# A change to a kernel

A Trainium2 kernel in raw Bass. Each change is traced through the code before it is run; then its result is given, and at the end why.

## The inputs

From the reference program:

~~~python
D_MODEL = 1024
BATCH = 1
SEQ = 512
DEPTH = 1
GLA_HEADS = 4
GLA_DK = 128
GLA_DV = 128
GLA_RANK = 16
GLA_TAU = 16.0
GLA_CHUNK = 64
CONV_CH = D_MODEL // 2
CONV_K = 3
SWA_Q_HEADS = 8
SWA_KV_HEADS = 2
SWA_HEAD_DIM = 64
SWA_WINDOW = 128
D_FF = 2816
FFN_CONV_K = 3
N_BRANCH = 3
EPS = 1e-6
MIX_SIZES = (
    GLA_HEADS * GLA_DK,
    GLA_HEADS * GLA_DK,
    GLA_HEADS * GLA_DV,
    GLA_HEADS * GLA_DV,
    GLA_RANK,
    CONV_CH,
    CONV_CH,
    CONV_CH,
    SWA_Q_HEADS * SWA_HEAD_DIM,
    SWA_KV_HEADS * SWA_HEAD_DIM,
    SWA_KV_HEADS * SWA_HEAD_DIM,
    N_BRANCH * D_MODEL,
)
D_IN_TOTAL = sum(MIX_SIZES)
N_META = 16
D_MIX = 2 * D_MODEL
HG_WIDTH = D_MIX // 2
HG_DK = 128
HG_HEADS = HG_WIDTH // 128
HG_DV = HG_WIDTH // HG_HEADS
HG_KEY = HG_HEADS * HG_DK
HG_CHUNK = 16
M2_WIDTH = D_MIX - HG_WIDTH
M2_HEADDIM = 64
M2_HEADS = M2_WIDTH // M2_HEADDIM
M2_STATE = 128
M2_GROUPS = 2
M2_HPG = M2_HEADS // M2_GROUPS
M2_GN = M2_GROUPS * M2_STATE
M2_CONV = 4
def setup_inputs(seed=0):
    out = dict(first_inputs(seed))
    for name, value in second_inputs(seed + 1).items():
        if name != "x":
            out[name + "_2"] = value
    return out
def setup_inputs(seed=0):
    import zlib
    import numpy as np
    out = dict(_drawn_inputs(seed))
    spreads = {}
    factors = {'gla_b_alpha': 8.0,
     'gla_norm_g': 7.108,
     'swa_sinks': 8.0,
     'g_ffn': 3.373,
     'hg_lb_logits_2': 8.0,
     'hg_norm_w_2': 3.248,
     'm2_conv_b_2': 3.42,
     'm2_d_2': 2.761,
     'ffn_conv_b_2': 4.798}
    for name, (base, spread) in spreads.items():
        noise = np.random.default_rng([zlib.crc32(name.encode()), seed]).standard_normal(out[name].shape)
        drawn = base * np.exp(spread * noise) if base else spread * noise
        out[name] = jnp.asarray(drawn.astype(out[name].dtype))
    for name, factor in factors.items():
        out[name] = (out[name] * factor).astype(out[name].dtype)
    return out
~~~

## The kernel

This version passes the check below. Parts that the changes do not touch are left out, as marked.

~~~python
from contextlib import ExitStack
import numpy as np
import concourse.bass as bass
from concourse import mybir
ALU = mybir.AluOpType
ACT = mybir.ActivationFunctionType
AXX = mybir.AxisListType.X
F32 = mybir.dt.float32
F32R = mybir.dt.float32r
I32 = mybir.dt.int32
P = 128
D = 1024
KD = D // P
SEQ = 512
META = 16
T2 = META + SEQ
BLK = 128
NBLK = SEQ // BLK
BANK = 512
EPS = 1e-6
GLA_H, GLA_C, GLA_RANK, GLA_TAU = 4, 64, 16, 16.0
SWA_G, SWA_T, SWA_HD, SWA_W = 2, 4, 64, 128
# ... lines 23 to 26 left out
M2_T, M2_H, M2_G, M2_P = 8, 16, 2, 64
# ... lines 28 to 30 left out
PER = 8
RAW = 3
SPL = 3
AHEAD = SPL - 1
def plan():
    groups = []
    def full(kind, n, matrix, col, op="u", k=KD, k0=0):
        groups.append((kind, n, [(matrix, k0 + i, col, op, i) for i in range(k)]))
# ... lines 39 to 47 left out
    full("sk", 0, "w_in", o["sk"])
    full("sv", 0, "w_in", o["sv"])
    for t in range(SWA_T):
        full("sq", t, "w_in", (o["sq"] + t * SWA_HD, o["sq"] + (t + SWA_T) * SWA_HD))
    for t in range(CONV_T):
        for name in ("cc", "cx", "cb"):
            full(name, t, "w_in", o[name] + t * P)
    for m in range(KD):
        for br, matrix in enumerate(("w_gla_o", "w_conv_o", "w_swa_o")):
            full("gate", (m, br), "w_in", o["gates"] + br * D + m * P)
            full("y", (m, br), matrix, m * P, "y%d" % br, 4)
    for m in range(KD):
        full("wo", m, "w_o", m * P, "m")
    for j in range(FT):
        full("up", (j, 0), "w_up", j * P)
        full("up", (j, 1), "w_up", FF + j * P)
    for m in range(KD):
        full("down", m, "w_down", m * P, "a", FT)
    first2 = len(groups)
    hq, hf, hi, hg, mz, mx, mb, mc, dt = 0, 1024, 2048, 3072, 4096, 5120, 6144, 6400, 6656
    for h in range(HG_H):
        full("hf", h, "w_in_2", hf + h * P)
        full("hq", h, "w_in_2", hq + h * P)
        full("hi", h, "w_in_2", hi + h * P)
        full("hg", h, "w_in_2", hg + h * P)
    full("dt", 0, "w_in_2", dt)
    for g in range(M2_G):
        full("mb", g, "w_in_2", mb + g * P)
    for g in range(M2_G):
        full("mc", g, "w_in_2", mc + g * P)
# ... lines 78 to 85 stand in the diff
        full("up2", (j, 0), "ffn_w_up_2", j * P)
        full("up2", (j, 1), "ffn_w_up_2", FF + j * P)
    for m in range(KD):
        full("down2", m, "ffn_w_down_2", m * P, "a", FT)
    return groups, first2
GROUPS, FIRST2 = plan()
NG = len(GROUPS)
FIRST_UNIT = [0]
for _g in GROUPS:
    FIRST_UNIT.append(FIRST_UNIT[-1] + len(_g[2]))
UNITS = [u for g in GROUPS for u in g[2]]
SLABS = -(-len(UNITS) // PER)
GROUP_OF = {(k, i): n for n, (k, i, _) in enumerate(GROUPS)}
ENDS = sorted({FIRST_UNIT[g + 1] - 1 for g in range(NG)}
              | {min(PER * (s + 1), len(UNITS)) - 1 for s in range(SLABS)})
END_NO = {u: n + 1 for n, u in enumerate(ENDS)}
def group_end(g):
    return END_NO[FIRST_UNIT[g + 1] - 1]
def slab_end(s):
    return END_NO[min(PER * (s + 1), len(UNITS)) - 1]
# ... lines 106 to 108 left out
TURN = []
_used = [0] * (SLOTS1 + SLOTS2)
for _n in range(NG):
    TURN.append(_used[slot_of(_n)])
    _used[slot_of(_n)] += 1
LAST1 = [max(n for n in range(FIRST2) if slot_of(n) == s) for s in range(SLOTS1)]
def columns(g):
    kind = GROUPS[g][0]
    if g < FIRST2 or kind == "down2":
        return META, T2
    return (USED, T2) if kind in ("oh", "om", "up2") else (0, T2)
def base_of(g):
    n = columns(g)[1] - columns(g)[0]
    if g < FIRST2:
        return slot_of(g) * BANK
    first = 2 * BANK * (slot_of(g) - SLOTS1)
# ... lines 125 to 131 stand in the diff
                  ("m2convb", 12), ("dt_bias", 1), ("a_log", 1), ("m2d", 8), ("m2norm", 8), ("norm2", 8), ("g_final", 8),
                  ("fconv2", 6 * FT), ("fconvb2", 2 * FT), ("final", 8), ("eps", 1)):
    PCOL[_name] = NPAR
    NPAR += _n
def schedule():
    after = {g: [] for g in range(NG)}
    def put(kind, idx, *what):
        after[GROUP_OF[(kind, idx)]].extend(what)
    for n, names, heads, tail in (
        (0, ("gq", "gk", "gv", "gr"), GLA_H, (("sk", 0), ("sv", 0), ("sq", 0), ("sq", 1))),
        (GLA_H, ("hf", "hq", "hi", "hg"), HG_H, (("dt", 0), ("mb", 0), ("mb", 1), ("mc", 0))),
    ):
        for h in range(heads):
            at = [(k, h + 1) for k in names] if h + 1 < heads else tail
            put(names[3], h, ("prep", n + h))
            nxt = [(k, h + 2) for k in names] if h + 2 < heads else tail if h + 2 == heads else (
                ("sq", 2) if n == 0 else ("mc", 1),)
# ... lines 149 to 152 left out
            for stage, where in zip("abcd", at):
                put(*where, ("head_" + stage, n + h))
    for g in after:
        after[g].sort(key=lambda s: s[0] == "prep")
    put("sq", 3, ("swa_v", 0))
    fill = [(n, t) for t in range(CONV_T) for n in ("cc", "cx", "cb")]
    stages = [(s, 2 * b + g) for b in range(NBLK) for g in range(SWA_G) for s in ("swa_a", "swa_b", "swa_c")]
    for n, st in enumerate(stages):
        put(*fill[min(n // 2, len(fill) - 1)], st)
    for kind, which in (("wo", "g_ffn"), ("down", "norm1"), ("om", "norm2"), ("down2", "final")):
        for k in range(KD):
            put(kind, k, ("square", (which, k)))
        put(kind, KD - 1, ("norm", which))
    put("down", KD - 1, ("bounds", 0))
    put("hf", 0, ("second_start", 0))
    put("hq", 0, ("second_start", 1))
    put("mx", 0, ("ssm_dt", 0), ("ssm_bc", 0))
# ... lines 170 to 185 stand in the diff
        steps.extend(after[g])
    return steps
STEPS = schedule()
NORMS = ["g_mix", "g_ffn", "norm1", "norm2", "final"]
TILE_NO = {}
for _kind, _i in STEPS:
# ... lines 192 to 194 left out
    if _kind == "ssm_norm":
        _new = [("v2", 4 * _i + t) for t in range(4)]
    if _kind == "group":
# ... lines 198 to 203 left out
BOTH = ("gr", "hg", "hf", "hq", "up", "up2", "mx", "mb", "mc", "mz")
PART_NO = {g: n + 1 for n, g in enumerate(g for g in range(NG) if GROUPS[g][0] in BOTH)}
def m2_channel(kind, i):
    return i + {"mx": 0, "mb": M2_T, "mc": M2_T + M2_G}[kind]
def norm_columns(which):
    return {"norm2": (USED, T2)}.get(which, (META, T2))
def program(nc, weights, xT, metaT, params, consts, cmask, w_alpha, outT):
    with ExitStack() as ctx:
# ... lines 212 to 215 left out
        ps = ctx.enter_context(nc.psum_tensor("ps", [P, 8, BANK], F32))
        pf = ps[:].rearrange("p b n -> p (b n)")
# ... lines 218 to 225 left out
        ones = sb("ones", [P, P])
# ... lines 227 to 229 left out
        full = sb("full", [P, 2, T2])
# ... lines 231 to 235 left out
        def pc(name, i=0, rows=P):
            return par[0:rows, PCOL[name] + i:PCOL[name] + i + 1]
        def carve(arena):
            at = [0]
            def take(*shape, at_=None):
                n = int(np.prod(shape))
                a = at[0] if at_ is None else at_
                at[0] = max(at[0], a + n)
                v = arena[:, a:a + n]
                if len(shape) == 2:
                    v = v.rearrange("p (a b) -> p a b", b=shape[1])
                if len(shape) == 3:
                    v = v.rearrange("p (a b c) -> p a b c", b=shape[1], c=shape[2])
                return v
            return take, at
        s1 = ExitStack()
        y_hi = sb("y_hi", [P, 12, SEQ], F32R, s1)
        y_lo = sb("y_lo", [P, 12, SEQ], F32R, s1)
        s1a = ExitStack()
        arena1 = sb("arena1", [P, 27 * SEQ + 64], F32, s1a)
        s1a.close()
        m_hi = sb("m_hi", [P, KD, SEQ], F32R, s1)
        m_lo = sb("m_lo", [P, KD, SEQ], F32R, s1)
        mrg = sb("mrg", [P, 5, SEQ], F32, s1)
        s1.close()
        s2 = ExitStack()
        a_hi = sb("a_hi", [P, FT, SEQ], F32R, s2)
        a_lo = sb("a_lo", [P, FT, SEQ], F32R, s2)
        ffn = sb("ffn", [P, 7, SEQ], F32, s2)
        s2.close()
# ... lines 266 to 272 stand in the diff
        ge = take(4, SEQ)
        gt1, gt2, gcum = take(SEQ), take(SEQ), take(SEQ)
        g_qE, g_kE = take(SEQ), take(SEQ)
        g_kZ, g_qZ = take(NBLK, BLK), take(NBLK, BLK)
        g_kL, g_qB = take(NBLK, 64), take(NBLK, 64)
        qf1, kf1, vf1 = take(SEQ), take(SEQ), take(SEQ)
        g_attn, g_ktok, g_vtok, g_state = (take(NBLK, BLK) for _ in range(4))
        g_o, g_osq, g_or = take(SEQ), take(SEQ), take(SEQ)
        g_gate = take(2, SEQ)
        ga_sb, wal = take(SEQ), take(GLA_H * P)
        g_D, negb = take(NBLK), take(GLA_H)
        off = {"ge": 0, "gt1": 4 * SEQ, "gt2": 5 * SEQ, "gcum": 6 * SEQ, "qE": 7 * SEQ, "kZ": 9 * SEQ,
               "kL": 11 * SEQ, "qf": 12 * SEQ, "kf": 13 * SEQ, "attn": 15 * SEQ, "o": 19 * SEQ}
        s_q = take(SWA_T, SEQ, at_=off["ge"])
        s_k, s_vf = take(SEQ, at_=off["gt1"]), take(SEQ, at_=off["gt2"])
        s_vtok = take(NBLK, P, at_=off["gcum"])
        s_L = take(SWA_T, 256, at_=off["qE"])
        s_P = take(SWA_T, 256, at_=off["kZ"])
        s_PT = take(SWA_T, 2, BLK, at_=off["attn"])
        s_small = take(8, SWA_T, at_=off["kL"])
        c_c = take(SEQ, at_=off["qf"])
        c_u = take(SEQ + 2, at_=off["kf"])
        c_y, c_a = take(SEQ, at_=off["o"]), take(SEQ, at_=off["o"] + SEQ)
        take, at = carve(arena2[:, :])
# ... lines 297 to 313 left out
        m_bc = take(4, T2, at_=0)
        dt_t, ac_t, sp1, sp2 = (take(T2, at_=(4 + i) * T2) for i in range(4))
        cv = take(2, T2, at_=8 * T2)
        m_cols = take(2, NBLK, M2_H, at_=10 * T2)
        m_colm = take(2, M2_H, at_=10 * T2 + 2 * NBLK * M2_H)
        m_a = take(1, at_=10 * T2 + 2 * NBLK * M2_H + 2 * M2_H)
        m_al = take(2, NBLK, at_=10 * T2 + 2 * NBLK * M2_H + 2 * M2_H + 8)
        m_dte = take(2, NBLK, at_=10 * T2 + 2 * NBLK * M2_H + 2 * M2_H + 24)
        m_dec = take(2, NBLK, at_=10 * T2 + 2 * NBLK * M2_H + 2 * M2_H + 32)
        m_dtm = take(2, at_=10 * T2 + 2 * NBLK * M2_H + 2 * M2_H + 40)
        o2 = 12 * T2
        m_y = take(M2_T, T2, at_=o2)
        o2 += M2_T * T2
        m_bt = take(2, NBLK, P, at_=o2)
        m_btm = take(2, P, at_=o2 + 8 * P)
        m_cb = take(2, NBLK, BLK, at_=o2 + 10 * P)
        m_cbm = take(2, META, at_=o2 + 18 * P)
        o2 += 18 * P + 2 * META
        m_x = take(2, T2, at_=o2)
        o2 += 2 * T2
        m_er = take(2, T2, at_=o2)
        o2 += 2 * T2
# ... lines 336 to 344 stand in the diff
        x_in = [sem(f"x_in{i}") for i in range(KD // 2)]
        w_in = [sem(f"w_in{i}") for i in range(RAW)]
        w_hi_ok, w_lo_ok, unit_end = sem("w_hi_ok"), sem("w_lo_ok"), sem("unit_end")
        acc_free = [sem(f"acc_free{i}") for i in range(SLOTS1 + SLOTS2)]
        dve_chain, act_chain, zeroed = sem("dve_chain"), sem("act_chain"), sem("zeroed")
# ... lines 350 to 355 left out
        act_part, silu_ok, f_ok = sem("act_part"), sem("silu_ok"), sem("f_ok")
        negb_ok, lbd_ok, lbe_ok, lb_ok = sem("negb_ok"), sem("lbd_ok"), sem("lbe_ok"), sem("lb_ok")
        pa_ok, sp_ok, cum_ok, exp_ok, ready = (sem(x) for x in ("pa_ok", "sp_ok", "cum_ok", "exp_ok", "ready"))
        st_a, st_b, st_c, st_d = sem("st_a"), sem("st_b"), sem("st_c"), sem("st_d")
        attn_ok, tok_ok, state_ok, o_ok, r_ok = (sem(x) for x in ("attn_ok", "tok_ok", "state_ok", "o_ok", "r_ok"))
        sw_s, sw_m, sw_e, sw_p, sw_t, sw_pt, sw_o = (sem(f"swa_{x}") for x in
                                                     ("scores", "max", "exp", "prob", "turned", "probT", "out"))
# ... lines 363 to 369 stand in the diff
            return pf[0:rows, base_of(g):base_of(g) + c1 - c0]
        def product_done(eng, g):
            eng.wait_ge(unit_end, group_end(g))
        def evacuated(eng, g):
            eng.wait_ge(acc_free[slot_of(g)], TURN[g] + 1)
        def sums(which):
            c0, c1 = norm_columns(which)
            first = 7 * BANK if c1 - c0 <= BANK else 7 * BANK - (c1 - c0) // 2
            return first, c1 - c0
        def residual_ready(eng, which, k):
            if which == "g_mix":
                eng.wait_ge(x_in[k // 2], 16)
            else:
                evacuated(eng, GROUP_OF[({"g_ffn": "wo", "norm1": "down", "norm2": "om", "final": "down2"}[which], k)])
# ... lines 384 to 386 left out
        def _(sp):
# ... lines 388 to 391 left out
            for s in range(SLABS):
                if s >= RAW:
                    sp.wait_ge(w_lo_ok, s - RAW + 1)
                n = min(PER, len(UNITS) - PER * s) * UNIT
# ... lines 396 to 400 left out
                    sp.dma_start(h_res[:, :, 0:META], metaT.rearrange("(k p) t -> p k t", p=P)).then_inc(meta_in, 16)
            out_v = outT.rearrange("(k p) t -> p k t", p=P)
            for k in range(KD):
                sp.wait_ge(out_ok, k + 1)
                sp.dma_start(out_v[:, k, :], h_res[:, k, META:T2]).then_inc(out_done, 16)
# ... lines 406 to 416 stand in the diff
                return nc.tensor.matmul(out, lhsT, rhs, start=start, stop=stop)
            def turn(out, x):
                k = x.shape[0]
                return nc.tensor.transpose(out, x, ident[0:k, 0:k])
            def group(g):
                kind, idx, units = GROUPS[g]
                c0, c1 = columns(g)
                if TURN[g]:
                    evacuated(pe, [k for k in range(g) if slot_of(k) == slot_of(g)][-1])
                elif g >= FIRST2:
                    for k in LAST1:
                        evacuated(pe, k)
                rows = {"ga": GLA_RANK, "dt": M2_H}.get(kind, P)
                out = acc(g, rows)
                for n, (_, _, _, op, i) in enumerate(units):
                    u = FIRST_UNIT[g] + n
                    s, w = u // PER, UNIT * (u % PER)
                    if n == 0 or u % PER == 0:
                        pe.wait_ge(w_lo_ok, s + 1)
                    if op == "u":
                        hi, lo = u_hi[:, i, c0:c1], u_lo[:, i, c0:c1]
                        which = "g_mix" if g < GROUP_OF[("up", (0, 0))] else "g_ffn" if g < FIRST2 else (
                            "norm2" if kind == "up2" else "norm1")
                        pe.wait_ge(u_lo_ok, KD * NORMS.index(which) + i + 1)
                    elif op[0] == "y":
# ... lines 442 to 452 left out
                    else:
                        hi, lo = v_hi[:, i, c0:c1], v_lo[:, i, c0:c1]
                        pe.wait_ge(tile_lo, TILE_NO[("v" if kind == "oh" else "v2", i)])
# ... lines 456 to 475 left out
            def prep(n):
                if n < GLA_H:
# ... lines 478 to 482 left out
                    mm(ps[:, 7, :], wal[0:GLA_RANK, n * P:(n + 1) * P], ga_sb[0:GLA_RANK, :]).then_inc(pa_ok, 1)
# ... lines 484 to 524 left out
            def head_c(n):
                gla = n < GLA_H
                vt, at_, st, qz = (g_vtok, g_attn, g_state, g_qZ) if gla else (h_vtok, h_attn, h_state, qz2)
# ... lines 528 to 574 left out
            def swa_c(n):
# ... lines 576 to 580 left out
                for t in range(SWA_T):
                    js = range(1 if b == 0 else 0, 2)
                    for j in js:
                        last = mm(ps[lo, 3, t * BLK:(t + 1) * BLK], s_vtok[:, b - 1 + j, lo], s_PT[:, t, j, :],
                                  start=(j == js[0]), stop=(j == 1))
                last.then_inc(sw_o, 1)
            S = ssm_sem
# ... lines 588 to 596 left out
            def ssm_bc(g):
                pe.wait_ge(S["x"], 2 * M2_G if g else 2 * M2_G)
# ... lines 599 to 602 left out
                for b in range(NBLK):
                    cols = slice(META + b * BLK, META + (b + 1) * BLK)
                    turn(ps[:, 4, b * P:(b + 1) * P], m_bc[:, g, cols])
                    mm(ps[:, 5, b * P:(b + 1) * P], m_bc[:, g, cols], m_bc[:, 2 + g, cols])
                turn(ps[0:META, 7, 0:128], m_bc[:, g, 0:META])
                mm(ps[0:META, 7, 128:144], m_bc[:, g, 0:META], m_bc[:, 2 + g, 0:META]).then_inc(S["bct"], 1)
            def ssm_a(t):
                pe.wait_ge(S["x"], 2 * M2_G + t + 1)
                if t == 0:
                    pe.wait_ge(S["bt"], M2_G)
                    pe.wait_ge(S["cb"], M2_G)
# ... lines 614 to 619 stand in the diff
                    mm(ps[0:META, 7, 16 * i:16 * i + 16], pick[:, 0:META], ac_t[0:M2_H, 0:META])
                for b in range(NBLK):
                    turn(ps[:, 6, b * P:(b + 1) * P], m_x[:, t % 2, META + b * BLK:META + (b + 1) * BLK])
                turn(ps[0:META, 7, 32:160], m_x[:, t % 2, 0:META]).then_inc(S["A"], 1)
# ... lines 624 to 632 stand in the diff
                pe.wait_ge(S["attn"], t + 1)
                for i in range(2):
# ... lines 635 to 654 stand in the diff
                      "ssm_a": ssm_a, "ssm_b": ssm_b, "ssm_c": ssm_c, "ssm_sum": ssm_sum}
            for kind, i in STEPS:
                if kind in stages:
                    stages[kind](i)
        @block.scalar
        def _(act):
            chain = [0]
            table = [None]
            def f(out, in_, func, **k):
                if func in (ACT.Tanh, ACT.Sigmoid, ACT.Silu):
                    table[0] = func
                return nc.scalar.activation(out, in_, func, **k)
# ... lines 667 to 670 left out
            def link(ins):
                chain[0] += 1
                ins.then_inc(act_chain, 1)
                act.wait_ge(act_chain, chain[0])
            split = [0]
            def split_weights(g):
                until = min(SLABS, (FIRST_UNIT[g + 1] - 1) // PER + AHEAD + 1)
                for s in range(split[0], until):
                    n = min(PER, len(UNITS) - PER * s) * UNIT
# ... lines 680 to 683 left out
                split[0] = max(split[0], until)
            conv_no = [0]
            def group(g):
                split_weights(g)
                kind, i, _ = GROUPS[g]
                free = acc_free[slot_of(g)]
# ... lines 690 to 693 left out
                if kind == "ga":
                    f(ga_sb[0:GLA_RANK, :], x[0:GLA_RANK, :], ACT.Copy).then_inc(free, 1)
                elif kind == "gq":
                    if i:
                        act.wait_ge(ready, i)
                    f(qf1, x, ACT.Copy, scale=float(P) ** -0.5).then_inc(free, 1)
                elif kind == "gk":
                    f(kf1, x, ACT.Copy).then_inc(free, 1)
                elif kind in ("gv", "hi"):
# ... lines 703 to 705 left out
                    f(vf1 if kind == "gv" else vf2, x, ACT.Copy).then_inc(free, 1)
                elif kind in ("gr", "hg"):
# ... lines 708 to 710 left out
                    f(gate, x, ACT.Tanh, scale=0.5).then_inc(act_part, 1)
                elif kind in ("hf", "hq"):
# ... lines 713 to 715 left out
                    f((f2 if kind == "hf" else q2)[i % 2], x, ACT.Tanh, scale=0.5).then_inc(act_part, 1)
                elif kind == "sk":
                    act.wait_ge(ready, GLA_H)
                    f(s_k, x, ACT.Copy).then_inc(free, 1)
                elif kind == "sv":
                    f(s_vf, x, ACT.Copy).then_inc(free, 1)
                elif kind == "sq":
                    f(s_q[:, i, :], x, ACT.Copy, scale=float(SWA_HD) ** -0.5).then_inc(free, 1)
                elif kind == "cc":
# ... lines 725 to 728 left out
                    f(c_c, x, ACT.Copy).then_inc(free, 1)
                elif kind == "gate":
# ... lines 731 to 736 left out
                    f(mrg[:, 3 * ((3 * m + br) % 2), :], x, ACT.Sigmoid).then_inc(free, 1)
                elif kind in ("up", "up2"):
# ... lines 739 to 744 left out
                    if kind == "up":
                        f(dst, x, ACT.Identity, scale=pc("fconv", 3 * c + 2)).then_inc(act_part, 1)
                    else:
                        f(dst, x[:, META - USED:], ACT.Identity, scale=pc("fconv2", 3 * c + 2),
                          bias=pc("fconvb2", c)).then_inc(act_part, 1)
                    if half:
                        evacuated(act, g - 1)
                        f(ffn[:, 4 + j % 2, :], ffn[:, (j % 2) * 2, :], ACT.Silu).then_inc(silu_ok, 1)
                elif kind == "dt":
                    act.wait_ge(ready, GLA_H + HG_H)
                    b = pc("dt_bias", rows=M2_H)
                    exp_ln()
                    y = x[0:M2_H, :]
                    f(m_a[0:M2_H, :], pc("a_log", rows=M2_H), ACT.Exp)
                    link(f(sp1[0:M2_H, :], y, ACT.Abs, bias=b))
                    f(dt_t[0:M2_H, :], y, ACT.Relu, bias=b).then_inc(free, 1)
                    link(f(sp1[0:M2_H, :], sp1[0:M2_H, :], ACT.Exp, scale=-1.0))
                    f(sp1[0:M2_H, :], sp1[0:M2_H, :], ACT.Ln, bias=ones[0:M2_H, 0:1]).then_inc(ssm_sem["dt"], 1)
                elif kind in ("mb", "mc", "mx"):
# ... lines 764 to 766 left out
                    if n:
                        act.wait_ge(ssm_sem["x"], n)
                    f(cv[:, 0, :], x, ACT.Identity, scale=pc("m2conv", 4 * c + 3), bias=pc("m2convb", c))\
                        .then_inc(act_part, 1)
                    evacuated(act, g)
# ... lines 772 to 781 stand in the diff
            def square(which_k):
                which, k = which_k
                i = NORMS.index(which)
                residual_ready(act, which, k)
                c0, c1 = norm_columns(which)
# ... lines 787 to 789 left out
                f(full[:, k % 2, 0:n] if k else r_bc[:, 0:n], h_res[:, k, c0:c1], ACT.Square).then_inc(sq_ok, 1)
                if which == "norm1":
                    if k >= 3:
                        act.wait_ge(sq2_added, k - 2)
                    f(ffn[:, 1 + k % 2 if k else 0, :], h_res[:, k, c0:c1], ACT.Square, scale=pc("g_final", k))\
                        .then_inc(sq2_ok, 1)
                    if k == 0:
                        act.wait_ge(meta_in, 16)
                        f(ffn[:, 3, 0:KD * META].rearrange("p (k t) -> p k t", t=META), h_res[:, :, 0:META],
                          ACT.Square).then_inc(meta_sq, 1)
            def norm(which):
# ... lines 801 to 809 left out
                if which == "norm1":
                    r1, t = e2[:, 0, META:T2], e2[:, 1, META:T2]
                    root(r1, pf[:, first:first + n], D).then_inc(first_rstd, 1)
# ... lines 813 to 815 left out
                    f(r_bc[:, :], r_bc[:, :], ACT.Exp, scale=-0.5).then_inc(rstd_ok, 1)
                    c0, n = 0, T2
                else:
                    root(r_bc[:, 0:n], pf[:, first:first + n], D).then_inc(rstd_ok, 1)
                if which != "final":
                    for k in range(KD):
                        act.wait_ge(u_full, KD * i + k + 1)
                        f(u_hi[:, k, c0:c1], full[:, k % 2, 0:n], ACT.Copy).then_inc(u_hi_ok, 1)
            def bounds(_):
                act.wait_ge(lbd_ok, 1)
                f(lb, lb, ACT.Exp).then_inc(lbe_ok, 1)
            def prep(n):
                exp_ln()
                if n < GLA_H:
# ... lines 830 to 836 left out
                    f(gt2, x, ACT.Relu, scale=-1.0, bias=negb[:, n:n + 1]).then_inc(sp_ok, 1)
# ... lines 838 to 842 left out
                    f(ge[:, 3, :], gcum, ACT.Exp, scale=-s).then_inc(exp_ok, 1)
                else:
                    act.wait_ge(f_ok, n - GLA_H + 1)
                    f(lf2, f2[n % 2], ACT.Ln).then_inc(sp_ok, 1)
# ... lines 847 to 849 left out
                    f(h_mid, h_mid, ACT.Exp).then_inc(exp_ok, 1)
# ... lines 851 to 887 left out
            def swa_a(n):
# ... lines 889 to 897 left out
                f(s_small[:, 4, :], s_small[:, 2, :], ACT.Exp).then_inc(sw_e, 1)
            def swa_b(n):
# ... lines 900 to 903 left out
                f(s_PT[:, :, j:, :], pf[:, 6 * BANK:8 * BANK].rearrange("p (t j c) -> p t j c", j=2, c=BLK)[:, :, j:, :],
                  ACT.Copy).then_inc(sw_pt, 1)
            S = ssm_sem
            def ssm_dt(_):
                act.wait_ge(S["turned"], 1)
                f(m_cols, ps[:, 7, 0:128].rearrange("p (a b h) -> p a b h", a=2, b=NBLK), ACT.Copy)
                f(m_colm[0:META], ps[0:META, 7, 128:160].rearrange("p (a h) -> p a h", a=2), ACT.Copy)\
                    .then_inc(S["cols"], 1)
            def ssm_bc(g):
# ... lines 913 to 915 left out
                f(m_bt[:, g], ps[:, 4, :].rearrange("p (b t) -> p b t", t=P), ACT.Copy)
                act.wait_ge(S["cb"], g + 1)
                f(m_btm[0:META, g, :], ps[0:META, 7, 0:128], ACT.Copy).then_inc(S["bt"], 1)
            def ssm_a(t):
                act.wait_ge(S["A"], t + 1)
                for i in range(2):
                    f(m_er[:, i, META:T2], ps[:, 4 + i, :], ACT.Exp)
                    ends = ps[:, 4 + i, :].rearrange("p (b t) -> p b t", t=BLK)[:, :, BLK - 1]
                    f(m_al[:, i, :], ends, ACT.Copy)
                    last = f(m_dec[:, i, :], ends, ACT.Exp)
                last.then_inc(S["row"], 1)
                act.wait_ge(S["diff"], t + 1)
                f(m_at, m_at, ACT.Exp)
# ... lines 929 to 942 stand in the diff
                    stages[kind](i)
        @block.vector
        def _(dve):
            chain = [0]
            V = nc.vector
            S = ssm_sem
            def link(ins):
                chain[0] += 1
                ins.then_inc(dve_chain, 1)
                dve.wait_ge(dve_chain, chain[0])
            def tt(out, a, b, op):
                return V.tensor_tensor(out, a, b, op)
            def mul(out, a, b):
                return V.tensor_tensor(out, a, b, ALU.mult)
            def half_mul(out, a, b):
                return V.scalar_tensor_tensor(out=out, in0=a, scalar=0.5, in1=b, op0=ALU.mult, op1=ALU.mult)
            def madd(out, a, s, b):
                return V.scalar_tensor_tensor(out=out, in0=a, scalar=s, in1=b, op0=ALU.mult, op1=ALU.add)
            def twice_silu(out, th, x):
                return V.scalar_tensor_tensor(out=out, in0=th, scalar=1.0, in1=x, op0=ALU.add, op1=ALU.mult)
# ... lines 963 to 965 left out
            def group(g):
                kind, i, _ = GROUPS[g]
                free = acc_free[slot_of(g)]
                x = acc(g)
                if kind in BOTH:
                    dve.wait_ge(act_part, PART_NO[g])
                elif kind in ("y", "wo", "down", "oh", "om", "down2", "cx", "cb"):
                    product_done(dve, g)
                if kind in ("gr", "hg"):
                    gate = (g_gate if kind == "gr" else h_gate)[:, i % 2, :]
                    twice_silu(gate, gate, x).then_inc(free, 1)
                elif kind == "hf":
                    V.tensor_scalar(f2[i % 2], f2[i % 2], lb1[:, i:i + 1], lb[:, i:i + 1], ALU.mult, ALU.add).then_inc(free, 1)
                    dve.wait_ge(free, TURN[g] + 1)
                    V.tensor_scalar(k2, f2[i % 2], -1.0, 1.0, ALU.mult, ALU.add).then_inc(f_ok, 1)
                elif kind == "hq":
                    twice_silu(q2[i % 2], q2[i % 2], x).then_inc(free, 1)
                elif kind == "cx":
# ... lines 984 to 986 left out
                    mul(c_u[:, 2:], x, c_c).then_inc(free, 1)
                    dve.wait_ge(free, TURN[g] + 1)
# ... lines 989 to 991 left out
                elif kind == "cb":
                    mul(c_a, x, c_y).then_inc(free, 1)
                    dve.wait_ge(free, TURN[g] + 1)
                    parts(y_hi[:, GLA_H + i, :], y_lo[:, GLA_H + i, :], c_a)
                elif kind == "y":
# ... lines 997 to 999 left out
                    mul(mrg[:, 2 if br else 1, :], x, gate).then_inc(free, 1)
                    dve.wait_ge(free, TURN[g] + 1)
# ... lines 1002 to 1005 left out
                elif kind in ("wo", "down", "oh", "om", "down2"):
                    c0, c1 = columns(g)
                    tile = h_res[:, i, c0:c1]
                    tt(tile, x, tile, ALU.add).then_inc(free, 1)
                elif kind in ("up", "up2"):
# ... lines 1011 to 1013 left out
                    if kind == "up":
                        link(madd(dst[:, 1:], x[:, 0:SEQ - 1], pc("fconv", 3 * c + 1), dst[:, 1:]))
                        madd(dst[:, 2:], x[:, 0:SEQ - 2], pc("fconv", 3 * c), dst[:, 2:]).then_inc(free, 1)
                    else:
                        o = META - USED
                        link(madd(dst, x[:, o - 1:o - 1 + SEQ], pc("fconv2", 3 * c + 1), dst))
                        madd(dst, x[:, o - 2:o - 2 + SEQ], pc("fconv2", 3 * c), dst).then_inc(free, 1)
                    if half:
                        dve.wait_ge(free, TURN[g] + 1)
                        dve.wait_ge(silu_ok, j + 1 + (0 if kind == "up" else FT + M2_T + 2 * M2_G))
                        link(mul(ffn[:, 6, :], ffn[:, 4 + j % 2, :], dst))
                        parts(a_hi[:, j, :], a_lo[:, j, :], ffn[:, 6, :])
                elif kind == "dt":
# ... lines 1027 to 1029 left out
                    link(tt(dt_t[r, :], dt_t[r, :], sp1[r, :], ALU.add))
                    link(V.tensor_scalar(sp2[r, :], dt_t[r, :], m_a[r, 0:1], None, ALU.mult))
                    V.tensor_tensor_scan(ac_t[r, :], seg128[r, :], sp2[r, :], 0.0, ALU.mult, ALU.add)\
                        .then_inc(S["cum"], 1)
                elif kind in ("mb", "mc", "mx"):
                    c = m2_channel(kind, i)
                    dst = cv[:, 0, :]
                    link(madd(dst[:, 1:], x[:, 0:T2 - 1], pc("m2conv", 4 * c + 2), dst[:, 1:]))
                    link(madd(dst[:, 2:], x[:, 0:T2 - 2], pc("m2conv", 4 * c + 1), dst[:, 2:]))
                    madd(dst[:, 3:], x[:, 0:T2 - 3], pc("m2conv", 4 * c), dst[:, 3:]).then_inc(free, 1)
                    dve.wait_ge(silu_ok, FT + {"mb": 0, "mc": M2_G, "mx": 2 * M2_G}[kind] + i + 1)
                    out = {"mb": m_bc[:, i % 2, :], "mc": m_bc[:, 2 + i % 2, :], "mx": m_x[:, i % 2, :]}[kind]
# ... lines 1042 to 1052 stand in the diff
                c0, c1 = norm_columns(which)
                n = c1 - c0
                if (which, k) == ("g_mix", 0):
                    V.memset(ones[:, :], 1.0).then_inc(zeroed, 1)
                if k:
                    dve.wait_ge(sq_ok, KD * i + k + 1)
                    tt(r_bc[:, 0:n], r_bc[:, 0:n], full[:, k % 2, 0:n], ALU.add).then_inc(sq_added, 1)
                if which == "norm1" and k:
                    dve.wait_ge(sq2_ok, k + 1)
                    tt(ffn[:, 0, :], ffn[:, 0, :], ffn[:, 1 + k % 2, :], ALU.add).then_inc(sq2_added, 1)
                if which == "norm1" and k == 0:
                    dve.wait_ge(meta_sq, 1)
                    V.tensor_reduce(ffn[:, 4, 0:META], ffn[:, 3, 0:KD * META].rearrange("p (k t) -> p t k", t=META),
                                    AXX, ALU.add).then_inc(meta_sum, 1)
                    mul(gain1[:, :], par[:, PCOL["g_final"]:PCOL["g_final"] + KD],
                        par[:, PCOL["norm1"]:PCOL["norm1"] + KD])
            def norm(which):
# ... lines 1070 to 1075 left out
                if two:
                    r1, t = e2[:, 0, META:T2], e2[:, 1, META:T2]
                    dve.wait_ge(first_rstd, 1)
                    link(mul(t, ps[:, 6, :], r1))
                    mul(t, t, r1).then_inc(scaled_sum, 1)
                    dve.wait_ge(rstd_ok, i + 1)
                    link(mul(r_bc[:, META:T2], r_bc[:, META:T2], r1))
# ... lines 1083 to 1096 left out
                if which == "final":
                    for k in range(KD):
                        scaled(h_res[:, k, c0:c1], k, pc(which, k), slice(c0, c1), r_bc[:, 0:n]).then_inc(out_ok, 1)
# ... lines 1100 to 1111 left out
            def bounds(_):
# ... lines 1113 to 1118 left out
                tt(lb, lb, lb1, ALU.add).then_inc(lb_ok, 1)
# ... lines 1120 to 1131 left out
            def bc(v, n):
                return v.unsqueeze(len(v.shape)).broadcast_to(tuple(v.shape) + (n,))
            def prep(n):
                if n < GLA_H:
# ... lines 1136 to 1142 left out
                    tt(e[2], cum, bc(cum[:, :, GLA_C - 1], GLA_C), ALU.subtract).then_inc(cum_ok, 1)
# ... lines 1144 to 1160 left out
                    mul(g_qZ[:, :, GLA_C:], g_qB, bc(d[:, :, 0], GLA_C)).then_inc(ready, 1)
# ... lines 1162 to 1166 left out
                tt(whole[:, :, 0:HG_S], whole[:, :, 0:HG_S], bc(h_mid, HG_S), ALU.subtract).then_inc(cum_ok, 1)
# ... lines 1168 to 1228 left out
            def swa_a(n):
# ... lines 1230 to 1244 left out
                mul(s_P[:, :, c0:], s_P[:, :, c0:], bc(s_small[:, 5, :], 256 - c0)).then_inc(sw_p, 1)
            def swa_c(n):
                b, g = n // SWA_G, n % SWA_G
                rows = slice(SWA_HD * g, SWA_HD * (g + 1))
# ... lines 1249 to 1252 left out
                tt(y_lo[rows, 8:12, b * BLK:(b + 1) * BLK], x, hi, ALU.subtract).then_inc(sw_lo, 1)
# ... lines 1254 to 1256 left out
            def ssm_bc(g):
# ... lines 1258 to 1262 left out
            def ssm_a(t):
                g, h0 = t // 4, 2 * t
                rm = slice(0, META)
# ... lines 1266 to 1268 left out
                for i in range(2):
                    for b in range(NBLK):
                        V.tensor_scalar(m_at[:, i, b, :], ps[:, 4 + i, b * BLK:(b + 1) * BLK],
                                        m_cols[:, 0, b, h0 + i:h0 + i + 1], 0.0, ALU.subtract, ALU.min)
                    V.tensor_scalar(m_atm[rm, i, :], ps[rm, 7, 16 * i:16 * i + 16], m_colm[rm, 0, h0 + i:h0 + i + 1],
                                    0.0, ALU.subtract, ALU.min)
                    tt(m_dtm[rm, i:i + 1], ps[rm, 7, 16 * i + 15:16 * i + 16], m_colm[rm, 0, h0 + i:h0 + i + 1],
                       ALU.subtract)
                tt(m_dte, m_al, m_cols[:, 0, :, h0:h0 + 2].rearrange("p b i -> p i b"), ALU.subtract)\
                    .then_inc(S["diff"], 1)
                for i in range(2):
                    mul(m_er[:, i, META:T2], m_er[:, i, META:T2], m_bc[:, 2 + g, META:T2])
# ... lines 1281 to 1293 stand in the diff
                    last = mul(m_atm[rm, i, :], m_atm[rm, i, :], m_cbm[rm, g, :])
                last.then_inc(S["attn"], 1)
            def ssm_b(t):
                dve.wait_ge(S["B"], t + 1)
                link(V.tensor_copy(m_st[:, 0, :], ps[:, 7, 160:288]))
                for b in range(NBLK - 1):
                    for i in range(2):
                        c = slice(M2_P * i, M2_P * (i + 1))
                        last = madd(m_st[:, b + 1, c], m_st[:, b, c], m_dec[:, i, b:b + 1],
                                    ps[:, 6, b * P + M2_P * i:b * P + M2_P * (i + 1)])
                    if b < NBLK - 2:
                        link(last)
                last.then_inc(S["state"], 1)
            def ssm_c(t):
# ... lines 1308 to 1324 stand in the diff
                    stages[kind](i)
def constants():
    c = np.zeros((P, 416 + 2 * T2 + SEQ), np.float32)
    c[:, 0:128] = np.eye(P)
    i, j = np.arange(P)[:, None], np.arange(2 * SWA_W)[None, :]
# ... lines 1330 to 1335 left out
    c[:, 416 + 2 * T2:] = (np.arange(SEQ) % GLA_C != 0)
    mask = (np.arange(P)[:, None] <= np.arange(P)[None, :]).astype(np.int32)
    return c, mask
def lay_out(a):
# ... lines 1340 to 1347 left out
    w = np.zeros((SLABS, P, PER * UNIT), np.float32)
    for u, (name, k, col, _, _) in enumerate(UNITS):
# ... lines 1350 to 1352 left out
        w[u // PER, :, UNIT * (u % PER):UNIT * (u % PER) + m.shape[1]] = m
    p = np.zeros((P, NPAR), np.float32)
    def put(name, v):
        p[:, PCOL[name]:PCOL[name] + v.shape[1]] = v
# ... lines 1357 to 1390 left out
~~~

## The check

Each version is built for the chip and then run in the instruction-level simulator with its race detector on. The run must end, and the outputs must be finite and agree with the reference within bounds. A version can fail by a data race, a semaphore race, a deadlock, NaN or inf, wrong values, a read of memory that it has not written, or a refusal by the build. The simulator fills memory that was never written with NaN and refuses most reads of bytes that still belong to an earlier tile.

## Change 1, to the kernel above

~~~diff
--- before.py
+++ after.py
@@ -78,8 +78,9 @@
     for t in range(M2_T):
         full("mx", t, "w_in_2", mx + t * P)
         full("oh", t, "w_out_2", t * P, "v")
-    for t in range(M2_T):
-        full("mz", t, "w_in_2", mz + t * P)
+        if t:
+            full("mz", t - 1, "w_in_2", mz + (t - 1) * P)
+    full("mz", M2_T - 1, "w_in_2", mz + (M2_T - 1) * P)
     for m in range(KD):
         full("om", m, "w_out_2", m * P, "v", KD, KD)
     for j in range(FT):
@@ -125,7 +126,6 @@
     return first if n <= BANK else first + BANK - n // 2
 def halves(n):
     return [(0, n)] if n <= BANK else [(0, n // 2), (n // 2, n)]
-SSM_SUM = 6 * BANK - T2 // 2
 PCOL, NPAR = {}, 0
 for _name, _n in (("g_mix", 8), ("g_ffn", 8), ("b_alpha", 4), ("gla_norm", 4), ("conv", 12), ("sinks", 8),
                   ("fconv", 6 * FT), ("norm1", 8), ("lb0", 8), ("lb1", 8), ("hg_norm", 8), ("m2conv", 48),
@@ -170,16 +170,13 @@
     put("oh", 0, ("ssm_bc", 1))
     for t in range(M2_T):
         put("oh", t, ("ssm_a", t))
-        if t + 1 < M2_T:
-            put("mx", t + 1, ("ssm_b", t))
-            after[GROUP_OF[("oh", t + 1)]].insert(0, ("ssm_c", t))
-        else:
-            put("mz", 0, ("ssm_b", t))
-            put("mz", 1, ("ssm_c", t))
-    for t in range(M2_T):
-        put("mz", min(t + 1, M2_T - 1), ("ssm_sum", t))
-        if t % 4 == 3:
-            put("mz", min(t + 1, M2_T - 1), ("ssm_norm", t // 4))
+    put("mx", 1, ("ssm_b", 0), ("ssm_c", 0))
+    for t in range(1, M2_T):
+        put("mz", t - 1, ("ssm_gate", t - 1), ("ssm_b", t))
+        if t == 5:
+            put("mz", t - 1, ("ssm_sum", 0))
+        put(*(("mx", t + 1) if t + 1 < M2_T else ("mz", t)), ("ssm_c", t))
+    put("mz", M2_T - 1, ("ssm_gate", M2_T - 1), ("ssm_norm", 0), ("ssm_sum", 1), ("ssm_norm", 1))
     steps = [("square", ("g_mix", k)) for k in range(KD)] + [("norm", "g_mix")]
     for g in range(NG):
         steps.append(("group", g))
@@ -266,7 +263,7 @@
         s3 = ExitStack()
         v_hi = sb("v_hi", [P, KD, T2], F32R, s3)
         v_lo = sb("v_lo", [P, KD, T2], F32R, s3)
-        N3 = 18144
+        N3 = 18400
         arena2 = sb("arena2", [P, N3], F32, s3)
         s3.close()
         take, at = carve(arena1[:, :])
@@ -336,9 +333,12 @@
         m_at = take(2, NBLK, BLK, at_=o2)
         m_atm = take(2, META, at_=o2 + 8 * BLK)
         o2 += 8 * BLK + 2 * META
-        m_xt = take(3, NBLK, P, at_=o2)
-        m_xtm = take(3, P, at_=o2 + 12 * P)
-        o2 += 15 * P
+        m_xt = take(2, NBLK, P, at_=o2)
+        m_xtm = take(2, P, at_=o2 + 8 * P)
+        o2 += 10 * P
+        m_z = take(2, T2, at_=6 * T2)
+        m_sq = take(2, T2, at_=o2)
+        o2 += 2 * T2
         m_st = take(NBLK, P, at_=11 * T2)
         assert max(o2, hg_end) <= N3, (o2, hg_end, N3)
         par_in, meta_in, alpha_in = sem("par_in"), sem("meta_in"), sem("alpha_in")
@@ -363,7 +363,7 @@
         sv_t, sv_ok, sw_hi, sw_lo = sem("sv_turned"), sem("sv_ok"), sem("swa_hi"), sem("swa_lo")
         ssm_sem = {x: sem("ssm_" + x) for x in
                    ("a0", "dt", "cum", "turned", "cols", "bct", "bt", "cb", "x", "A", "row", "diff", "exp", "alast",
-                    "dte", "xt", "attn", "ce", "B", "state", "C", "y", "sq", "sum", "r", "n")}
+                    "dte", "xt", "attn", "ce", "B", "state", "C", "y", "gated", "sq", "added", "sum", "r")}
         block = ctx.enter_context(nc.Block())
         def acc(g, rows=P):
             c0, c1 = columns(g)
@@ -406,11 +406,28 @@
             sp.wait_ge(out_done, 16 * KD)
         @block.gpsimd
         def _(pool):
-            for s in range(SLABS):
+            def slab(s):
                 n = min(PER, len(UNITS) - PER * s) * UNIT
                 pool.wait_ge(w_hi_ok, s + 1)
                 nc.gpsimd.tensor_tensor(w_lo[:, s % SPL, 0:n], w_raw[:, s % RAW, 0:n], w_hi[:, s % SPL, 0:n],
                                         ALU.subtract).then_inc(w_lo_ok, 1)
+            def ssm_gate(t):
+                if t % 4 == 0:
+                    return
+                pool.wait_ge(ssm_sem["sq"], t + 1)
+                if t % 4 > 1:
+                    pool.wait_ge(ssm_sem["added"], 3 * (t // 4) + t % 4 - 1)
+                total = m_sq[:, t // 4, :]
+                nc.gpsimd.tensor_tensor(total, total, m_z[:, t % 2, :], ALU.add).then_inc(ssm_sem["added"], 1)
+            done = 0
+            for kind, i in STEPS:
+                if kind == "group":
+                    until = min(SLABS, (FIRST_UNIT[i + 1] - 1) // PER + AHEAD + 1)
+                    for s in range(done, until):
+                        slab(s)
+                    done = max(done, until)
+                elif kind == "ssm_gate":
+                    ssm_gate(i)
         @block.tensor
         def _(pe):
             def mm(out, lhsT, rhs, start=True, stop=True):
@@ -614,6 +631,8 @@
                 else:
                     pe.wait_ge(S["y"], t)
                     pe.wait_ge(S["state"], t)
+                if t == 6:
+                    pe.wait_ge(S["r"], 1)
                 for i in range(2):
                     pick = ident[0:M2_H, 2 * t + i:2 * t + i + 1].broadcast_to((M2_H, P))
                     mm(ps[:, 4 + i, :], pick, ac_t[0:M2_H, META:T2])
@@ -624,9 +643,9 @@
             def ssm_b(t):
                 g = t // 4
                 pe.wait_ge(S["xt"], t + 1)
-                mm(ps[:, 7, 160:288], m_btm[0:META, g, :], m_xtm[0:META, 2, :])
+                mm(ps[:, 7, 160:288], m_btm[0:META, g, :], m_xtm[0:META, 1, :])
                 for b in range(NBLK - 1):
-                    last = mm(ps[:, 6, b * P:(b + 1) * P], m_bt[:, g, b, :], m_xt[:, 2, b, :])
+                    last = mm(ps[:, 6, b * P:(b + 1) * P], m_bt[:, g, b, :], m_xt[:, 1, b, :])
                 last.then_inc(S["B"], 1)
             def ssm_c(t):
                 pe.wait_ge(S["state"], t + 1)
@@ -635,20 +654,16 @@
                     rows = slice(M2_P * i, M2_P * (i + 1))
                     for b in range(NBLK):
                         out = ps[rows, 4, b * P:(b + 1) * P]
-                        mm(out, m_xt[:, 1, b, rows], m_at[:, i, b, :], stop=False)
+                        mm(out, m_xt[:, 0, b, rows], m_at[:, i, b, :], stop=False)
                         mm(out, m_st[:, b, rows], m_er[:, i, META + b * BLK:META + (b + 1) * BLK], start=False)
-                    last = mm(ps[rows, 7, 288:304], m_xtm[0:META, 1, rows], m_atm[0:META, i, :])
+                    last = mm(ps[rows, 7, 288:304], m_xtm[0:META, 0, rows], m_atm[0:META, i, :])
                 last.then_inc(S["C"], 1)
-            def ssm_sum(t):
-                pe.wait_ge(S["sq"], t + 1)
-                if t == 0:
-                    pe.wait_ge(S["state"], M2_T)
-                if t == 4:
-                    pe.wait_ge(S["r"], 1)
-                for a, b in halves(T2):
-                    last = mm(pf[:, SSM_SUM + a:SSM_SUM + b], ones[:, :], cv[:, t % 2, a:b],
-                              start=(t % 4 == 0), stop=(t % 4 == 3))
-                last.then_inc(S["sum"], 1)
+            def ssm_sum(g):
+                pe.wait_ge(S["added"], 3 * (g + 1))
+                pe.wait_ge(S["attn"], 6 if g == 0 else M2_T)
+                pe.wait_ge(S["y"], 5 if g == 0 else M2_T)
+                mm(ps[:, 5, :], ones[:, :], m_sq[:, g, META:T2])
+                mm(ps[:, 7, 304:320], ones[:, :], m_sq[:, g, 0:META]).then_inc(S["sum"], 1)
             stages = {"norm": norm, "group": group, "prep": prep, "head_a": head_a, "head_b": head_b,
                       "head_c": head_c, "head_d": head_d, "swa_v": lambda _: swa_v(), "swa_a": swa_a,
                       "swa_b": swa_b, "swa_c": swa_c, "ssm_dt": lambda _: ssm_dt(), "ssm_bc": ssm_bc,
@@ -772,10 +787,8 @@
                     f(cv[:, 1, :], cv[:, 0, :], ACT.Tanh, scale=0.5).then_inc(silu_ok, 1)
                 elif kind == "mz":
                     if i >= 2:
-                        act.wait_ge(ssm_sem["sum"], i - 1)
-                    else:
-                        act.wait_ge(ssm_sem["x"], 2 * M2_G + M2_T)
-                    f(cv[:, i % 2, :], x, ACT.Tanh, scale=0.5).then_inc(act_part, 1)
+                        act.wait_ge(ssm_sem["added"], 3 * ((i - 2) // 4) + (i - 2) % 4)
+                    f(m_z[:, i % 2, :], x, ACT.Tanh, scale=0.5).then_inc(act_part, 1)
             def root(out, x, n):
                 link(f(out, x, ACT.Ln, scale=1.0 / n, bias=pc("eps")))
                 return f(out, out, ACT.Exp, scale=-0.5)
@@ -929,14 +942,20 @@
                 f(m_atm[0:META], m_atm[0:META], ACT.Exp)
                 f(m_dte, m_dte, ACT.Exp)
                 f(m_dtm[0:META, :], m_dtm[0:META, :], ACT.Exp).then_inc(S["exp"], 1)
-            def ssm_norm(g):
+            def ssm_gate(t):
+                act.wait_ge(S["gated"], t + 1)
+                out = m_z[:, t % 2, :] if t % 4 else m_sq[:, t // 4, :]
+                f(out, m_y[:, t, :], ACT.Square).then_inc(S["sq"], 1)
+            def ssm_sum(g):
                 exp_ln()
-                act.wait_ge(S["sum"], 4 * g + 4)
-                act.wait_ge(S["C"], M2_T)
-                root(m_er[:, g, :], pf[:, SSM_SUM:SSM_SUM + T2], SEQ).then_inc(S["r"], 1)
+                act.wait_ge(S["sum"], g + 1)
+                r = m_sq[:, g, :]
+                f(r[:, META:T2], ps[:, 5, :], ACT.Ln, scale=1.0 / SEQ, bias=pc("eps"))
+                link(f(r[:, 0:META], ps[:, 7, 304:320], ACT.Ln, scale=1.0 / SEQ, bias=pc("eps")))
+                f(r, r, ACT.Exp, scale=-0.5).then_inc(S["r"], 1)
             stages = {"square": square, "norm": norm, "bounds": bounds, "group": group, "prep": prep, "head_a": head_a, "head_c": head_c,
                       "head_d": head_d, "swa_v": swa_v, "swa_a": swa_a, "swa_b": swa_b, "ssm_dt": ssm_dt,
-                      "ssm_bc": ssm_bc, "ssm_a": ssm_a, "ssm_norm": ssm_norm}
+                      "ssm_bc": ssm_bc, "ssm_a": ssm_a, "ssm_gate": ssm_gate, "ssm_sum": ssm_sum}
             for kind, i in STEPS:
                 if kind in stages:
                     nc.scalar.drain()
@@ -1042,11 +1061,8 @@
                     link(twice_silu(out, cv[:, 1, :], dst))
                     V.tensor_scalar(out, out, 0.5, None, ALU.mult).then_inc(S["x"], 1)
                 elif kind == "mz":
-                    z = cv[:, i % 2, :]
+                    z = m_z[:, i % 2, :]
                     twice_silu(z, z, x).then_inc(free, 1)
-                    dve.wait_ge(free, TURN[g] + 1)
-                    link(half_mul(m_y[:, i, :], m_y[:, i, :], z))
-                    mul(z, m_y[:, i, :], m_y[:, i, :]).then_inc(S["sq"], 1)
             def square(which_k):
                 which, k = which_k
                 i = NORMS.index(which)
@@ -1281,13 +1297,13 @@
                 xt = ps[:, 6, :].rearrange("p (b i d) -> p b i d", b=NBLK, i=2)
                 xtm = ps[rm, 7, 32:160].rearrange("p (i d) -> p i d", i=2)
                 split = "p b (i d) -> p b i d"
-                mul(m_xt[:, 1].rearrange(split, i=2), xt, bc(m_cols[:, 1, :, h0:h0 + 2], M2_P))
-                mul(m_xtm[rm, 1, :].rearrange("p (i d) -> p i d", i=2), xtm, bc(m_colm[rm, 1, h0:h0 + 2], M2_P))
+                mul(m_xt[:, 0].rearrange(split, i=2), xt, bc(m_cols[:, 1, :, h0:h0 + 2], M2_P))
+                mul(m_xtm[rm, 0, :].rearrange("p (i d) -> p i d", i=2), xtm, bc(m_colm[rm, 1, h0:h0 + 2], M2_P))
                 dve.wait_ge(S["exp"], t + 1)
                 mul(m_dte, m_dte, m_cols[:, 1, :, h0:h0 + 2].rearrange("p b i -> p i b"))
                 link(mul(m_dtm[rm, :], m_dtm[rm, :], m_colm[rm, 1, h0:h0 + 2]))
-                mul(m_xt[:, 2].rearrange(split, i=2), xt, bc(m_dte.rearrange("p i b -> p b i"), M2_P))
-                mul(m_xtm[rm, 2, :].rearrange("p (i d) -> p i d", i=2), xtm, bc(m_dtm[rm, :], M2_P))\
+                mul(m_xt[:, 1].rearrange(split, i=2), xt, bc(m_dte.rearrange("p i b -> p b i"), M2_P))
+                mul(m_xtm[rm, 1, :].rearrange("p (i d) -> p i d", i=2), xtm, bc(m_dtm[rm, :], M2_P))\
                     .then_inc(S["xt"], 1)
                 for i in range(2):
                     mul(m_at[:, i], m_at[:, i], m_cb[:, g])
@@ -1308,17 +1324,22 @@
                 dve.wait_ge(S["C"], t + 1)
                 madd(m_y[:, t, META:T2], m_x[:, t % 2, META:T2], pc("m2d", t), ps[:, 4, :])
                 madd(m_y[:, t, 0:META], m_x[:, t % 2, 0:META], pc("m2d", t), ps[:, 7, 288:304]).then_inc(S["y"], 1)
+            def ssm_gate(t):
+                evacuated(dve, GROUP_OF[("mz", t)])
+                dve.wait_ge(S["y"], t + 1)
+                half_mul(m_y[:, t, :], m_y[:, t, :], m_z[:, t % 2, :]).then_inc(S["gated"], 1)
             def ssm_norm(g):
                 dve.wait_ge(S["r"], g + 1)
                 product_done(dve, GROUP_OF[("oh", KD - 1)])
                 for t in range(4 * g, 4 * g + 4):
                     y = m_y[:, t, :]
-                    link(V.scalar_tensor_tensor(out=y, in0=y, scalar=pc("m2norm", t), in1=m_er[:, g, :],
+                    link(V.scalar_tensor_tensor(out=y, in0=y, scalar=pc("m2norm", t), in1=m_sq[:, g, :],
                                                 op0=ALU.mult, op1=ALU.mult))
                     parts(v_hi[:, t, :], v_lo[:, t, :], y)
             stages = {"square": square, "norm": norm, "bounds": bounds, "second_start": second_start, "group": group, "prep": prep, "head_a": head_a, "head_b": head_b,
                       "head_d": head_d, "swa_a": swa_a, "swa_c": swa_c, "ssm_dt": ssm_dt,
-                      "ssm_bc": ssm_bc, "ssm_a": ssm_a, "ssm_b": ssm_b, "ssm_c": ssm_c, "ssm_norm": ssm_norm}
+                      "ssm_bc": ssm_bc, "ssm_a": ssm_a, "ssm_b": ssm_b, "ssm_c": ssm_c, "ssm_gate": ssm_gate,
+                      "ssm_norm": ssm_norm}
             for kind, i in STEPS:
                 if kind in stages:
                     V.drain()
~~~

### Trace

1. Hunks in order.
 - plan: `mz(t-1)` now follows `oh(t)`, and `mz7` comes last.
 - `SSM_SUM` is removed (it spanned banks 5 and 6).
 - schedule: new `ssm_gate`, `ssm_b`/`ssm_c` moved, `ssm_sum` takes a group 0/1.
 - `N3` 18144 to 18400.
 - Arena: `m_xt`/`m_xtm` shrink from 3 to 2 slots; `m_z` at 6·T2; `m_sq` at the end.
 - Semaphores `gated`, `added` replace `n`.
 - Pool walks STEPS and adds squares.
 - PE: `ssm_a(6)` waits `r`; `m_xt` indices shift; `ssm_sum(g)` writes bank 5 and bank 7 columns 304:320.
 - ACT: `mz` into `m_z`, `ssm_gate` squares, `ssm_sum` makes the root.
 - DVE: `mz` is split into group and `ssm_gate`; `ssm_norm` reads `m_sq`.

2. Order by hand: mx0 (dt, bc0), oh0 (bc1, a0), mx1 (b0, c0), oh1 (a1), mz0 (gate0, b1), mx2 (c1), oh2 (a2), mz1 (gate1, b2). Middle: oh5 (a5), mz4 (gate4, b5, sum0), mx6 (c5), oh6 (a6), mz5 (gate5, b6). End: oh7 (a7), mz6 (gate6, b7), mz7 (c7, gate7, norm0, sum1, norm1). Each c(t) precedes gate(t), and each b(t) follows a(t).

3. Arena size. 24·528 = 12672; plus 18·128+32 = 2336 gives 15008; plus 1056 (`m_at`, `m_atm`) gives 16064; plus 1280 gives 17344; plus 1056 (`m_sq`) gives 18400. The assert holds with equality for this part; `hg_end` was already at most 18144. The arena grows 1024 bytes per partition; the SBUF total needs allocation lines that are left out.

4. Does `m_z` at 6·T2 destroy live data? Those words are `sp1` and `sp2`. Their last printed users are the `dt` adds and scan, which end at `S["cum"]`. Nothing printed reads them later, and ACT reaches mz0 after gated work that depends on the scan's results. `m_sq` covers words 17344 to 18400, which the head tiles do not reach.

5. Semaphore `added`. Pool increments at t = 1, 2, 3, 5, 6, 7, giving 1 to 6. Its waits are t=2: 1, t=3: 2, t=6: 4, t=7: 5, each the preceding add's value. At t=1 and t=5, `sq` at 2 and 6 covers both the copy written into `m_sq` and the square in `m_z[1]`. The Trainium skill warns that successive Pool instructions are no barrier across cores; here every core touches its own partitions and the chain of waits is present as well.

6. Reuse of `m_z`. ACT `mz` i=2 waits 0: `m_z[0]` at t=0 is read only by DVE, last in `half_mul`, and ACT already passed `gated` ≥ 1. i=3 waits 1, i=4 waits 2, i=5 waits 3, i=6 waits 3 (t=4 has no add, `gated` ≥ 5 was passed), i=7 waits 4 (the t=5 add). ACT's square into `m_z[t%2]` follows `gated` t+1, after DVE's read. DVE waits on its own `free` and `y` before `half_mul`. All ordered.

7. Can Pool deadlock? At each group it produces slabs through AHEAD beyond the group, the same bound ACT uses. It blocks only at gate(t) on ACT's gate(t), which needs DVE's gate(t), mz(t) and c(t), all earlier in STEPS and fed by slabs already made. No cycle appears; the ACT split waits are left out.

8. Moved SSM stages. `m_st`: b(t) at mz(t-1) follows c(t-1) at mx(t), and DVE has passed `C` ≥ t there. `m_xt[:, 0]` is read by c, `m_xt[:, 1]` by b; DVE a(t) rewrites them after its own `ssm_c(t-1)` and `ssm_b(t-1)`. `m_x[(t+1)%2]` is rewritten at mx(t+1), after c(t-1). c(t) then still finds `m_x[t%2]`. `silu_ok` counts are unaffected because `mz` never increments it.

9. PSUM for the new sum. Its waits at g=0 are `added` ≥ 3, `attn` ≥ 6 and `y` ≥ 5. Bank 5: last used by a(5); ACT's reads end before `exp` and DVE's before `attn` 6. Closed by `pe.wait_ge(S["attn"], 6 ...)`.

10. Bank 7 at g=0: who else is in it? PE has just issued `ssm_b(5)`, which writes `ps[:, 7, 160:288]` and increments `B` to 6. DVE then runs `link(V.tensor_copy(m_st[:, 0, :], ps[:, 7, 160:288]))`. PE proceeds to `mm(ps[:, 7, 304:320], ones[:, :], m_sq[:, g, 0:META])`. Is that write ordered after the copy? `added` 3 stems from gate 3; `attn` 6 from a(5), before the copy in DVE's queue; `y` 5 from c(4), also before it. Only `state` ≥ 6 would follow the copy, and PE does not wait for it until `ssm_c(5)`. So a PE write and a DVE read sit in one bank, all four quadrants, with nothing ordering them. The columns differ, but the Trainium skill's PSUM page counts any two engines in the same bank and quadrant as a collision, disjoint columns included.

11. After the sum: ACT reads `ps[:, 7, 304:320]` for the Ln. PE's next stages are group mx6 and `ssm_c(5)`, which writes `ps[rows, 7, 288:304]`. Its waits are `state` 6 and `attn` 6, both DVE's. The new `pe.wait_ge(S["r"], 1)` stands only in `ssm_a(6)`, after c(5). So PE's write in bank 7 and ACT's read are unordered as well, and so is DVE's read of 288:304 in c(5) against ACT's. Neither mx6's slot waits nor its slab waits name sum0 on ACT.

12. Does the remaining code keep such bank discipline? `ssm_bc` on ACT waits `cb` before its bank 7 read, and the removed sum waited `state` at M2_T before touching bank 6. At g=1 the new sum waits `y` ≥ 8, which implies `state` 8 and c(7) read out, and nothing SSM follows. Only g=0 leaves the gap.

13. Data and operands. `m_sq[:, g]` is complete at `added` 3(g+1). ACT overwrites it only after `sum`. Norm scales by `m_sq` after `r`, and `product_done` of oh7 protects `v_hi`. Pool touches SBUF only. The column sums are over 512 channels, with scale 1/SEQ = 1/512, so values come out right.

14. Weighing. Arithmetic, counts and liveness hold. The bank 7 overlap in sum0 stands, first against DVE's copy of b(5), then between ACT's read and PE's c(5). The bytes are disjoint, and the 512-column product ahead of the small one may keep the first pair apart in time; a check by bytes or by actual overlap could miss it. A check by bank and ordering meets it. The forecast is a race report on PSUM bank 7.

Verdict before the run: it fails with a data race (chance of passing: 36 in 100).

### Result

The version failed with a data race.

~~~text
PsumBankConflict: PSUM bank conflict (core 0): DVE READ(ps) and the earlier PE WRITE(ps) both use PSUM bank 7, partitions 0-31, and nothing orders them: the earlier instruction is PE instruction #6889 and engine DVE is only synchronized with PE instructions through #6887.
Prior Instruction I-10327 :  PE Matmult out=[dt.float32@ps_set+3888:[[4096, 128], [1, 16]]] in=[dt.float32@arena2_set+17344:[[18400, 128], [1, 16]], dt.float32@ones_set:[[128, 128], [1, 128]]] start_tensor_calc=True stop_tensor_calc=True tile_size=(128, 128) tile_position=(0, 0)  update:S[ssm_sum]++1
Current Instruction I-19527 : DVE TensorCopy wait:S[ssm_B]>=6 out=[dt.float32@arena2_set+5808:[[18400, 128], [1, 128]]] in=[dt.float32@ps_set+3744:[[4096, 128], [1, 128]]]  update:S[dve_chain]++1
~~~

## Trying a fix

Step 10 found this fault: PE instruction #6889 is `ssm_sum(0)`'s matmul into bank 7 at ps+3888 (columns 304:320); the DVE TensorCopy waiting on `ssm_B` >= 6 reads ps+3744, columns 160:288. PE needs `state` 6 before it. Step 11's later overlap needs `r` 1 before `ssm_c(5)`.

~~~diff
--- before.py
+++ after.py
@@ -650,4 +650,6 @@
             def ssm_c(t):
                 pe.wait_ge(S["state"], t + 1)
+                if t == 5:
+                    pe.wait_ge(S["r"], 1)
                 pe.wait_ge(S["attn"], t + 1)
                 for i in range(2):
@@ -662,4 +664,5 @@
                 pe.wait_ge(S["added"], 3 * (g + 1))
                 pe.wait_ge(S["attn"], 6 if g == 0 else M2_T)
+                pe.wait_ge(S["state"], 6 if g == 0 else M2_T)
                 pe.wait_ge(S["y"], 5 if g == 0 else M2_T)
                 mm(ps[:, 5, :], ones[:, :], m_sq[:, g, META:T2])
~~~

`state` 6 comes after the linked copy, so the sum follows DVE's read. `r` 1 comes after ACT's Ln, so `ssm_c(5)` follows it, and DVE's own read follows through `C` 6. Both increments come from stages earlier in `STEPS`, so no cycle appears, and no space is added. The second sum already has this order through `y` 8. What remains is a fault elsewhere in the arena or in left-out lines that the first stop hid. Chance of passing: 85 in 100.

The patched version passed the check.

The run confirms that both waits together pass; neither was tried alone, and the patched version was not run on a chip. The patch cures the fault. It gives up the overlap of both matmuls of `ssm_sum(0)` with DVE's `ssm_b(5)`, since `state` 6 is raised at the end of that stage and the wait stands before both, and the overlap of `ssm_c(5)` with ACT's root. For g=1 the `state` wait adds nothing to `y` 8, and the `r` wait at `t == 6` is now redundant, since `ssm_c(5)` has already waited.

## Why change 1 failed

The rule that decides the case comes from the PSUM page: engines must be kept apart by bank and quadrant, not by address. Before the change the sums stood in banks 5 and 6 and first ran after the last `ssm_c`, behind `state` at `M2_T`.

A chip could be harmed too: the page says that overlapping accesses, disjoint columns included, raise `PSUM_COLLISION` and can return wrong data. Whether these two overlap in time there was not run.

The trace in hindsight. The forecast before the first run was right; step 10 decided it, with the reported pair. The result settles step 14's doubt: for two engines in one PSUM bank and quadrant, the checker does not go by bytes.

Step 11 is partly false: "so is DVE's read of 288:304 in c(5) against ACT's". DVE's `group` for `mx` 6 waits `act_part`, which ACT raises only after the linked Ln, so that read was ordered already. PE's c(5) write against the Ln does stand unordered in the printed lines of the failing version. No run reported it; the patched version closes it with the `r` wait in `ssm_c`.

Step 7's "It blocks only at gate(t)" is false: `pool.wait_ge(w_hi_ok, s + 1)` blocks too. Step 12's "nothing SSM follows" is false: `("ssm_norm", 1)` follows, without PSUM. Steps 3, 4, 7 and 11 rested partly on left-out lines, step 11 for the slot waits, since the body of `slot_of` is not printed.

To carry over. When a reduction is moved between stages that share PSUM, list every other engine's pending access to each bank and quadrant it writes, disjoint columns included. Check that a wait, directly or through a chain of waits, orders its write after that access. Then do the same for the engine that reads the result and the next access by another engine to that bank and quadrant.
